# A change to a kernel

A Trainium2 kernel in raw Bass. Each change is traced through the code before it is run; then its result is given, and at the end why.

## The inputs

From the reference program:

~~~python
D_MODEL = 1024
BATCH = 1
SEQ = 256
DEPTH = 2
FOX_HEADS = 8
FOX_HEAD_DIM = 64
FOX_WIDTH = FOX_HEADS * FOX_HEAD_DIM
Q_BLOCK = 128
CONV_CHANNELS = D_MODEL // 2
CONV_WIDTH = 31
MLSTM_HEADS = 8
MLSTM_HEAD_DIM = 128
MLSTM_WIDTH = MLSTM_HEADS * MLSTM_HEAD_DIM
MLSTM_CONV_WIDTH = 4
MLSTM_CHUNK = 64
D_FF = 2816
N_EXPERTS = 8
TOP_K = 2
D_FF_EXPERT = 3584
EPS = 1e-6
IN0_WIDTH = 3 * FOX_WIDTH + FOX_HEADS + 2 * CONV_CHANNELS
IN1_WIDTH = 3 * MLSTM_WIDTH + 2 * MLSTM_HEADS
kernel_name = "fox_conformer_mlstm_moe_hybrid"
_drawn_inputs = setup_inputs
def setup_inputs(seed: int = 0) -> dict:
    key = jax.random.key(seed)
    ks = iter(jax.random.split(key, 32))
    def nrm(shape, scale):
        return jax.random.normal(next(ks), shape, jnp.float32) * scale
    def gain(n):
        return 1.0 + nrm((n,), 0.02)
    D = D_MODEL
    return {
        "x": nrm((BATCH, SEQ, D), 1.0),
        "l0_norm1_g": gain(D),
        "l0_w_in": nrm((D, IN0_WIDTH), D ** -0.5),
        "l0_b_f": 2.0 + nrm((FOX_HEADS,), 0.5),
        "l0_dw_w": nrm((CONV_WIDTH, CONV_CHANNELS), CONV_WIDTH ** -0.5),
        "l0_dw_b": nrm((CONV_CHANNELS,), 0.02),
        "l0_cln_g": gain(CONV_CHANNELS),
        "l0_cln_b": nrm((CONV_CHANNELS,), 0.02),
        "l0_w_out": nrm((FOX_WIDTH + CONV_CHANNELS, D), (FOX_WIDTH + CONV_CHANNELS) ** -0.5),
        "l0_norm2_g": gain(D),
        "l0_w_gate": nrm((D, D_FF), D ** -0.5),
        "l0_w_up": nrm((D, D_FF), D ** -0.5),
        "l0_w_down": nrm((D_FF, D), D_FF ** -0.5),
        "l1_norm1_g": gain(D),
        "l1_w_in": nrm((D, IN1_WIDTH), D ** -0.5),
        "l1_b_i": nrm((MLSTM_HEADS,), 0.1),
        "l1_b_f": 3.0 + nrm((MLSTM_HEADS,), 0.5),
        "l1_conv_w": nrm((MLSTM_CONV_WIDTH, MLSTM_WIDTH), MLSTM_CONV_WIDTH ** -0.5),
        "l1_conv_b": nrm((MLSTM_WIDTH,), 0.02),
        "l1_wq_head": nrm((MLSTM_HEADS, MLSTM_HEAD_DIM, MLSTM_HEAD_DIM), MLSTM_HEAD_DIM ** -0.5),
        "l1_wk_head": nrm((MLSTM_HEADS, MLSTM_HEAD_DIM, MLSTM_HEAD_DIM), MLSTM_HEAD_DIM ** -0.5),
        "l1_hnorm_g": gain(MLSTM_WIDTH),
        "l1_w_out": nrm((MLSTM_WIDTH, D), MLSTM_WIDTH ** -0.5),
        "l1_norm2_g": gain(D),
        "l1_router": nrm((D, N_EXPERTS), D ** -0.5),
        "l1_e_gate": nrm((N_EXPERTS, D, D_FF_EXPERT), D ** -0.5),
        "l1_e_up": nrm((N_EXPERTS, D, D_FF_EXPERT), D ** -0.5),
        "l1_e_down": nrm((N_EXPERTS, D_FF_EXPERT, D), D_FF_EXPERT ** -0.5),
        "final_norm_g": gain(D),
    }
def setup_inputs(seed=0):
    import zlib
    import numpy as np
    out = dict(_drawn_inputs(seed))
    spreads = {}
    factors = {'l1_b_i': 64.0,
     'l1_hnorm_g': 2.86,
     'final_norm_g': 7.426,
     'l0_cln_b': 2.674,
     'l1_norm2_g': 6.124}
    for name, (base, spread) in spreads.items():
        noise = np.random.default_rng([zlib.crc32(name.encode()), seed]).standard_normal(out[name].shape)
        drawn = base * np.exp(spread * noise) if base else spread * noise
        out[name] = __import__('jax').numpy.asarray(drawn.astype(out[name].dtype))
    for name, factor in factors.items():
        out[name] = (out[name] * factor).astype(out[name].dtype)
    return out
~~~

## The kernel

This version passes the check below. Parts that the changes do not touch are left out, as marked.

~~~python
from contextlib import ExitStack
import concourse.bass as bass
from concourse import mybir
ALU = mybir.AluOpType
ACT = mybir.ActivationFunctionType
AX_X = mybir.AxisListType.X
F32 = mybir.dt.float32
F32R = mybir.dt.float32r
I32 = mybir.dt.int32
P = 128
# ... lines 11 to 16 stand in the diff
ARENA = 19200
COLS = 4096
def bass_hybrid_trunk(nc, x, l0_norm1_g, l0_w_in, l0_b_f, l0_dw_w, l0_dw_b, l0_cln_g, l0_cln_b, l0_w_out,
                      l0_norm2_g, l0_w_gate, l0_w_up, l0_w_down, l1_norm1_g, l1_w_in, l1_b_i, l1_b_f,
                      l1_conv_w, l1_conv_b, l1_wq_head, l1_wk_head, l1_hnorm_g, l1_w_out, l1_norm2_g,
                      l1_router, l1_e_gate, l1_e_up, l1_e_down, final_norm_g, out):
    _, T, D = x.shape
    TT = T // P
    KD = D // P
    H = l0_b_f.shape[0]
    DH = 64
# ... lines 28 to 31 left out
    TAPS1 = l1_conv_w.shape[0]
    DFF = l0_w_gate.shape[1]
    NF = DFF // P
    NE, _, DFE = l1_e_gate.shape
    GROUPS = DFE // TILE
    CPG = TILE // P
# ... lines 38 to 40 left out
    def wide(w, c0, n):
        return w[:, c0:c0 + n].rearrange("(k p) n -> p k n", p=P)
    front = []
    for c0 in (3 * FW + H, 3 * FW + H + CC, 0, FW, 2 * FW):
        front.append([(wide(l0_w_in, c0, TILE), 0, TILE)])
    for half in range(2):
        front.append([(wide(l0_w_out, half * TILE, TILE), 0, TILE)])
    PAIRS = DFF // 256
    for p in range(PAIRS):
        front.append([(wide(l0_w_gate, p * 256, 256), 0, 256), (wide(l0_w_up, p * 256, 256), KD * 256, 256)])
    DOWNS = -(-NF // 4)
# ... lines 52 to 58 stand in the diff
        front.append([(wide(l1_w_out, half * TILE, TILE), 0, TILE)])
    T_GLU, T_Q, T_K, T_V, T_OUT0, T_PAIR = 0, 2, 3, 4, 5, 7
    T_DOWN = T_PAIR + PAIRS
# ... lines 62 to 74 stand in the diff
        arena_at = nc.sbuf_base
        arena = sb("arena", [P, ARENA])
        class Phase:
            def __init__(self):
                self.at = 0
            def __call__(self, name, shape, dt=F32):
                words = 1
                for n in shape[1:]:
                    words *= n
                t = nc.alloc_sbuf_tensor_at(name, shape, dt, offset=arena_at + 4 * self.at)
                self.at += words
                assert self.at <= ARENA, name
# ... lines 87 to 92 stand in the diff
        ch_mean = layers("ch_mean", [P, P])
        mask_qk = layers("mask_qk", [P, P])
        mask_kq = layers("mask_kq", [P, P])
        neg_sel = layers("neg_sel", [H, H, P])
# ... lines 97 to 101 left out
        prm = sb("prm", [P, P])
        dww = layers("dww", [P, P])
        wf = layers("wf", [P, KD, H])
        wif = layers("wif", [P, KD, 2 * H])
        wr = sb("wr", [P, KD, NE])
        bf0 = sb("bf0", [P, H])
        bif1 = sb("bif1", [P, 2 * H])
# ... lines 109 to 115 left out
        def region(start, *dims):
            n = 1
            for d in dims:
                n *= d
            v = work[:, start:start + n]
            if len(dims) == 2:
                v = v.rearrange("p (a b) -> p a b", a=dims[0])
            if len(dims) == 3:
                v = v.rearrange("p (a b c) -> p a b c", a=dims[0], b=dims[1])
            return v
# ... lines 126 to 131 left out
        lnc = region(5240, NC4, T)
        lnsq = region(6264, NC4, T)
        catT = region(7288, KD, T)
        probs = region(9336, 2, 3 * P)
        probsT = region(10104, 2, 3 * P)
        att = region(10872, TT, FW)
# ... lines 138 to 150 stand in the diff
        wts = region(13096, 2, 3 * P)
        num = region(0, TT, H, P + 1)
# ... lines 153 to 159 stand in the diff
        x_lo = moe("x_lo", [P, KD, CAP], F32R)
        h_hi = moe("h_hi", [P, 2, TILE], F32R)
        h_lo = moe("h_lo", [P, 2, TILE], F32R)
        ye = moe("ye", [P, D])
# ... lines 164 to 170 left out
        ps = [ctx.enter_context(nc.psum_tensor(f"bank{b}", [P, 512], F32)) for b in range(8)]
        G_NORM = [0, 8, 16, 24]
        C_DWB, C_CLNG, C_CLNB, C_CB1, C_HN, C_CW1 = 32, 36, 40, 44, 52, 60
# ... lines 174 to 177 left out
        def S3(i):
            return small[:, i, :].rearrange("p (t h) -> p t h", t=TT)
        landed = [sem(f"landed{i}") for i in range(RING)]
        tiles_used = sem("tiles_used")
# ... lines 182 to 192 left out
        sq_done = sem("sq_done")
        var_ready = sem("var_ready")
        rstd_ready = sem("rstd_ready")
        xn_ready = sem("xn_ready")
# ... lines 197 to 202 stand in the diff
        logf_ready = sem("logf_ready")
        cum_ready = sem("cum_ready")
        cum_copied = sem("cum_copied")
        cumT_ready = sem("cumT_ready")
# ... lines 207 to 227 left out
        pT_copied = sem("pT_copied")
        pv_ready = sem("pv_ready")
        att_ready = sem("att_ready")
        attT_ready = sem("attT_ready")
# ... lines 232 to 240 stand in the diff
        conv1_tap = sem("conv1_tap")
        uT_ready = sem("uT_ready")
        v1_ready = sem("v1_ready")
        v1_copied = sem("v1_copied")
        o1_ready = sem("o1_ready")
        og_ready = sem("og_ready")
# ... lines 247 to 293 left out
        ye_act = sem("ye_act")
        y_done = sem("y_done")
        y_added = sem("y_added")
        moe_done = sem("moe_done")
# ... lines 298 to 304 stand in the diff
        landed_at = []
        for t, parts in enumerate(front):
            slot_count[slot(t)] += 16 * len(parts)
            landed_at.append(slot_count[slot(t)])
# ... lines 309 to 313 left out
        order.append((2, GROUPS - 1))
        def expert_tile(q, n):
            j = q * NT + n
            s = (FRONT + j) % RING
# ... lines 318 to 323 stand in the diff
            for t in range(TT):
                sp.dma_start(xres[:, t, :], x[0, t * P:(t + 1) * P, :]).then_inc(x_in, 16)
            for dst, w in ((wf, wide(l0_w_in, 3 * FW, H)), (wif, wide(l1_w_in, 3 * D, 2 * H)), (wr, wide(l1_router, 0, NE))):
                sp.dma_start(dst[:, :, :], w).then_inc(small_in, 16)
# ... lines 328 to 335 stand in the diff
                    sp.dma_start(dst, src).then_inc(landed[slot(t)], 16)
            def load_expert(pair, q, e):
# ... lines 338 to 345 stand in the diff
                    if kind < 2:
                        src = row[:, g * TILE:(g + 1) * TILE]
                    else:
                        src = row[g * TILE:(g + 1) * TILE, :]
                    k = src.shape[0] // P
                    sp.dma_start(ring[:, s, :].rearrange("p (k n) -> p k n", k=k),
                                 src.rearrange("(k p) n -> p k n", p=P)).then_inc(landed[s], 16)
# ... lines 353 to 355 left out
            sp.wait_ge(flag_ready, 1)
# ... lines 357 to 362 left out
            for t in range(TT):
                sp.wait_ge(fin_ready, t + 1)
                sp.dma_start(out[0, t * P:(t + 1) * P, :], xn[:, t, :]).then_inc(stored, 16)
            sp.wait_ge(stored, 16 * TT)
        @block.gpsimd
        def _(pool):
            pool.memset(ident[:, :], 0.0).then_inc(pool_chain, 1)
# ... lines 370 to 407 left out
        def _(act):
# ... lines 409 to 420 left out
            act.dma_start(bif1[:, 0:H], l1_b_i.partition_broadcast(P)).then_inc(small_in, 16)
            act.dma_start(bif1[:, H:2 * H], l1_b_f.partition_broadcast(P)).then_inc(small_in, 16)
            def norm_squares(i):
# ... lines 424 to 429 left out
                for t in range(TT):
                    act.activation(xn[:, t, :], xres[:, t, :], ACT.Square,
                                   accum_out=ss[:, 0, t:t + 1]).then_inc(sq_done, 1)
            def norm_gains(i):
                for b in (0, 2):
                    act.wait_ge(xT_ready, 4 * i + b + 1)
# ... lines 436 to 441 stand in the diff
                act.wait_ge(act_chain, i + 1)
                act.activation(S(l), S(e), ACT.Ln, bias=1.0).then_inc(ln_ready, 1)
            norm_squares(0)
            act.wait_ge(prm_ready, 2)
            norm_gains(0)
            log_sigmoid_part(0, 1, 2, 3)
            for c in range(NC4):
                act.wait_ge(glu_ready, c + 1)
                act.activation(glu_sg[:, c, :], ps[1 + c][:, T:2 * T], ACT.Sigmoid).then_inc(sg_ready, 1)
            for c in range(NC4):
                act.wait_ge(qk_ready, c + 1)
                b = (5, 6, 7, 0)[c]
                act.activation(qT0[:, c, :], ps[b][:, 0:T], ACT.Copy, scale=DH ** -0.5).then_inc(qk_copied, 1)
                act.activation(kT0[:, c, :], ps[b][:, T:2 * T], ACT.Copy).then_inc(qk_copied, 1)
            for t in range(TT):
                act.wait_ge(v_ready, t + 1)
                act.activation(v0[:, t, :], ps[1 + t][:, :], ACT.Copy).then_inc(v_copied, 1)
            for h in range(H):
# ... lines 460 to 463 left out
                act.activation(probs[:, h % 2, 0:P], ps[b][:, 0:P], ACT.Exp, bias=S3(5)[:, 0, h:h + 1],
                               accum_out=S3(6)[:, 0, h:h + 1]).then_inc(exp_ready, 1)
                act.activation(probs[:, h % 2, P:3 * P], ps[b][:, P:3 * P], ACT.Exp, bias=S3(5)[:, 1, h:h + 1],
                               accum_out=S3(6)[:, 1, h:h + 1]).then_inc(exp_ready, 1)
# ... lines 468 to 472 left out
            act.wait_ge(ln_scaled, 1)
            for c in range(NC4):
                act.activation(catT[:, NC4 + c, :], conv[:, c, :], ACT.Silu, scale=prm[:, C_CLNG + c:C_CLNG + c + 1],
                               bias=prm[:, C_CLNB + c:C_CLNB + c + 1]).then_inc(convT_ready, 1)
# ... lines 477 to 509 stand in the diff
                act.activation(qT1[:, h, :], ps[b][:, 0:T], ACT.Copy).then_inc(qk1_copied, 1)
                act.activation(kT1[:, h, :], ps[b][:, T:2 * T], ACT.Copy, scale=P ** -0.5).then_inc(qk1_copied, 1)
            act.wait_ge(m_ready, 1)
            act.activation(S(21), S(20), ACT.Exp, scale=-1.0).then_inc(enm_ready, 1)
            def num_copy(h):
                act.wait_ge(num_ready, h + 1)
                act.activation(num[:, :, h, :], ps[5 + h % 2][:, :].rearrange("p (t d) -> p t d", t=TT)[:, :, 0:P + 1],
                               ACT.Copy).then_inc(num_copied, 1)
            for h in range(H):
# ... lines 519 to 521 left out
                act.activation(dec[:, h % 2, 0:2 * P], ps[3 + h % 2][:, 0:2 * P], ACT.Exp,
                               bias=S3(16)[:, 0, h:h + 1]).then_inc(act_chain, 1)
                act.activation(dec[:, h % 2, 2 * P:3 * P], ps[3 + h % 2][:, 2 * P:3 * P], ACT.Exp,
                               bias=S3(16)[:, 1, h:h + 1]).then_inc(dec_ready, 1)
# ... lines 526 to 531 left out
            for b in (0, 2):
                act.wait_ge(hcT_ready, b + 1)
                for k in (2 * b, 2 * b + 1):
                    act.activation(catT1[:, k, :], ps[4 + b][:, (k % 2) * T:(k % 2 + 1) * T], ACT.Copy,
                                   scale=prm[:, C_HN + k:C_HN + k + 1]).then_inc(hcT_act, 1)
            norm_squares(3)
            act.wait_ge(xn_ready, 8)
# ... lines 539 to 542 left out
            def expert(pair, q):
                def count(sem, n, per):
                    act.wait_ge(sem, pair * (2 * per) + (q * per + n))
                def hi(u):
                    s, at = expert_tile(q, u // 2)
                    if u % 2 == 0:
                        act.wait_ge(landed[s], pair * PER_PAIR + at)
                    count(split_used, u + 1, 2 * NT)
                    act.activation(w_hi[:, u % SPLITS, :], half_tile(s, u % 2), ACT.Copy).then_inc(hi_ready, 1)
# ... lines 552 to 585 left out
        def _(dve):
            links = [0]
            def link(ins):
                links[0] += 1
                ins.then_inc(dve_chain, 1)
                dve.wait_ge(dve_chain, links[0])
            def bc(ap, n):
                return ap.unsqueeze(2).broadcast_to([ap.shape[0], ap.shape[1], n])
            def both(ap):
                return ap.unsqueeze(1).broadcast_to([ap.shape[0], TT, ap.shape[1]])
            def norm_scale(i):
                dve.wait_ge(sq_done, 2 * i + 2)
                dve.tensor_scalar(ss[:, 1, :], ss[:, 0, :], 1.0 / D, EPS, ALU.mult, ALU.add).then_inc(var_ready, 1)
# ... lines 599 to 601 left out
                for t in range(TT):
                    dve.tensor_scalar(xn[:, t, :], xres[:, t, :], ss[:, 2, t:t + 1], None, ALU.mult).then_inc(xn_ready, 1)
            def norm_gains(i):
                for b in (1, 3):
                    dve.wait_ge(xT_ready, 4 * i + b + 1)
# ... lines 607 to 612 stand in the diff
                    half, t = n // 2, n % 2
                    v = xres[:, t, half * 512:(half + 1) * 512]
                    dve.tensor_tensor(v, v, ps[banks[n]][:, :], ALU.add).then_inc(res_added, 1)
            def neg_abs(i, z, az):
                dve.scalar_tensor_tensor(out=S(az), in0=S(z), scalar=-1.0, in1=S(z), op0=ALU.mult,
                                         op1=ALU.min).then_inc(absz_ready, 1)
            def log_f(i, z, l, lf):
                dve.wait_ge(ln_ready, i + 1)
                dve.scalar_tensor_tensor(out=S(lf), in0=S(z), scalar=0.0, in1=S(l), op0=ALU.min,
                                         op1=ALU.subtract).then_inc(logf_ready, 1)
            dve.wait_ge(prm_T, 1)
            dve.tensor_copy(prm[:, 0:N_ROWS1], ps[7][:, 0:N_ROWS1]).then_inc(prm_ready, 1)
# ... lines 625 to 629 left out
            dve.wait_ge(gate_pre, 1)
# ... lines 631 to 633 left out
            def glu(c):
# ... lines 635 to 637 left out
                dve.tensor_tensor(upad[:, c, PAD0:PAD0 + T], ps[1 + c][:, 0:T], glu_sg[:, c, :], ALU.mult).then_inc(u_ready, 1)
            glu(0)
            dve.wait_ge(cum_ready, 1)
            dve.tensor_copy(S(7), ps[0][:, 16:16 + TT * H]).then_inc(cum_copied, 1)
# ... lines 642 to 671 left out
            for h in range(H + 1):
# ... lines 673 to 678 left out
                if h == 5:
                    dve.wait_ge(conv_tap, NC4 * TAPS)
                    dve.wait_ge(ln_mean, 1)
                    dve.tensor_tensor(lnc, conv, ps[3][:, 0:T].unsqueeze(1).broadcast_to([P, NC4, T]),
                                      ALU.subtract).then_inc(lnc_ready, 1)
                if h == 7:
                    dve.wait_ge(ln_var, 1)
                    dve.tensor_scalar(lnvar, ps[4][:, 0:T], EPS, None, ALU.add).then_inc(lnvar_ready, 1)
# ... lines 687 to 690 left out
            dve.tensor_tensor(conv, lnc, lnvar.unsqueeze(1).broadcast_to([P, NC4, T]), ALU.mult).then_inc(ln_scaled, 1)
            dve.wait_ge(pv_ready, H)
            for t in range(TT):
                dve.tensor_tensor(att[:, t, :].rearrange("p (h d) -> p h d", h=H),
                                  ps[1 + t][:, :].rearrange("p (h d) -> p h d", h=H), bc(S3(8)[:, t, :], DH),
                                  ALU.mult).then_inc(att_ready, 1)
            dve.wait_ge(attT_ready, 2)
# ... lines 698 to 727 stand in the diff
            dve.wait_ge(cumT_ready, 2)
            link(dve.tensor_copy(aT[:, :], ps[0][0:H, 128:128 + T]))
            dve.tensor_tensor_scan(GT[:, :], aT[:, :], aT[:, :], 0.0, ALU.max, ALU.max).then_inc(gT_ready, 1)
            dve.wait_ge(gt_back, 1)
            dve.tensor_tensor(S(20), S(15), ps[0][:, 400:400 + TT * H], ALU.add).then_inc(m_ready, 1)
            for h in range(H):
# ... lines 734 to 736 left out
                dve.tensor_tensor(wts[:, h % 2, :], ps[1 + h % 2][:, 0:3 * P], dec[:, h % 2, :], ALU.mult).then_inc(w_ready, 1)
# ... lines 738 to 744 left out
            dve.wait_ge(og_ready, 4)
# ... lines 746 to 748 left out
            dve.tensor_tensor(hc, hc, og, ALU.mult).then_inc(hc_ready, 1)
            dve.wait_ge(hsq_ready, 2)
            link(dve.tensor_reduce(S(31), hsq.rearrange("p t (h d) -> p (t h) d", h=H), AX_X, ALU.add))
            dve.tensor_scalar(S(32), S(31), 1.0 / P, EPS, ALU.mult, ALU.add).then_inc(hvar_ready, 1)
            dve.wait_ge(hrstd_ready, 1)
            dve.wait_ge(hc_ready, 1)
            for t in range(TT):
                v = hc[:, t, :].rearrange("p (h d) -> p h d", h=H)
                dve.tensor_tensor(v, v, bc(S3(33)[:, t, :], P), ALU.mult).then_inc(hn_ready, 1)
# ... lines 758 to 793 left out
            def expert(pair, q, e, r=None):
                def count(sem, n, per):
                    dve.wait_ge(sem, pair * (2 * per) + (q * per + n))
                def lo(u):
                    s, _ = expert_tile(q, u // 2)
                    count(hi_ready, u + 1, 2 * NT)
                    dve.tensor_tensor(w_lo[:, u % SPLITS, :], half_tile(s, u % 2), w_hi[:, u % SPLITS, :].bitcast(F32),
                                      ALU.subtract).then_inc(lo_ready, 1)
# ... lines 802 to 837 left out
                for n in range(4):
                    count(y_done, n + 1, 4)
                    t, half = n // 2, n % 2
# ... lines 841 to 864 left out
        def _(pe):
            def arrived(t):
                pe.wait_ge(landed[slot(t)], landed_at[t])
            def turn(src, ready, i, done, frees=False):
                for b in range(4):
                    for k in (2 * b, 2 * b + 1):
                        for t in range(TT):
                            if b == 0 and k == 0:
                                pe.wait_ge(ready, 2 * i + t + 1)
                            last = pe.transpose(ps[4 + b][:, (k % 2) * T + t * P:(k % 2) * T + (t + 1) * P],
                                                src[:, t, k * P:(k + 1) * P], ident[:, :])
                            if frees and k == 0 and t == 0:
                                last.then_inc(tiles_used, 1)
                    last.then_inc(done, 1)
            def hT_wait(i):
                pe.wait_ge(hT_act, 4 * i + 4)
                pe.wait_ge(hT_dve, 4 * i + 4)
            def feature_major(o, w, c, frees=False):
                for k in range(KD):
                    last = pe.matmul(o, w[:, k, c * P:(c + 1) * P], hT[:, k, :], start=(k == 0), stop=(k == KD - 1))
                    if k == 0 and frees:
                        last.then_inc(tiles_used, 1)
                return last
            def token_major(o, w, t, src=hT, frees=False):
                for k in range(KD):
                    last = pe.matmul(o, src[:, k, t * P:(t + 1) * P], w[:, k, :], start=(k == 0), stop=(k == KD - 1))
                    if k == 0 and frees:
                        last.then_inc(tiles_used, 1)
                return last
# ... lines 894 to 897 left out
            def out_proj(stage, t0, src, banks):
                for n in range(4):
                    half, t = n // 2, n % 2
# ... lines 901 to 916 left out
            for c in range(NC4):
                feature_major(ps[1 + c][:, 0:T], tile(T_GLU, KD, TILE), c)
                feature_major(ps[1 + c][:, T:2 * T], tile(T_GLU + 1, KD, TILE), c,
                              frees=(c == NC4 - 1)).then_inc(glu_ready, 1)
# ... lines 921 to 941 left out
            def scores(h):
                lo, c, b = DH * (h % 2), h // 2, (0, 5)[h % 2]
# ... lines 944 to 960 left out
            def values(h):
                pe.wait_ge(pT_copied, h + 1)
                cols = slice(h * DH, (h + 1) * DH)
# ... lines 964 to 988 left out
            for j in range(FW // P):
                for t in range(TT):
                    last = pe.transpose(ps[(0, 5)[j // 2]][:, (j % 2) * T + t * P:(j % 2) * T + (t + 1) * P],
                                        att[:, t, j * P:(j + 1) * P], ident[:, :])
                if j % 2:
                    last.then_inc(attT_ready, 1)
            pe.wait_ge(attT_copied, 2)
# ... lines 996 to 1058 stand in the diff
            last.then_inc(gt_back, 1)
            arrived(T_QK1)
            w = tile(T_QK1, 2 * H, P)
            pe.wait_ge(v1_copied, 4)
            for h in range(H):
                b = (6, 7, 1, 2)[h % 4]
                pe.wait_ge(uT_ready, h + 1)
                if h == 3:
                    pe.wait_ge(og_ready, 1)
                if h >= 4:
# ... lines 1069 to 1075 stand in the diff
                if h >= 2:
                    pe.wait_ge(w_ready, h - 1)
                last = pe.matmul(s[:, 0:T], kT1[:, h, 0:P], qT1[:, h, :], start=True, stop=True)
                if h == 0:
                    last.then_inc(tiles_used, 1)
# ... lines 1081 to 1084 left out
                pe.matmul(e[:, T:T + P], ident[:, :], mask_kq[:, :], start=False, stop=True).then_inc(ex_ready, 1)
# ... lines 1086 to 1095 left out
            pe.wait_ge(og_ready, 4)
# ... lines 1097 to 1099 left out
                if i >= 1:
                    numerators(i - 1)
            turn(hc, hn_ready, 0, hcT_ready)
            pe.wait_ge(hcT_act, 4)
# ... lines 1104 to 1110 stand in the diff
            cumulate(ps[0][:, 64:64 + 2 * NE], S3(8)).then_inc(split_used, SPLITS - 1)
            pe.matmul(ps[0][:, 96:96 + NE], ones[:, :], S3(8)[:, 0, :], start=True, stop=False)
            pe.matmul(ps[0][:, 96:96 + NE], ones[:, :], S3(8)[:, 1, :], start=False, stop=True).then_inc(pos_ready, 1)
            def expert(pair, q):
# ... lines 1115 to 1131 left out
                for u in range(2 * NT):
# ... lines 1133 to 1150 left out
                    else:
# ... lines 1152 to 1154 left out
                        for kk in range(CPG // 2):
                            f = (u % 2) * (CPG // 2) + kk
                            rows = slice(f * P, (f + 1) * P)
                            first, final = g == 0 and f == 0, g == GROUPS - 1 and f == CPG - 1
# ... lines 1159 to 1173 left out
                for n in range(4):
                    t, half = n // 2, n % 2
# ... lines 1176 to 1195 left out
def kernel(**inputs):
# ... lines 1197 to 1202 left out
    for name in _INS:
        a = _np.ascontiguousarray(inputs[name])
        arrays[f"in_{name}_dram"] = a
        args.append(nc.dram_tensor(f"in_{name}_dram", a.shape, _mybir.dt.from_np(a.dtype), kind="ExternalInput").ap())
# ... lines 1207 to 1210 left out
~~~

## The check

Each version is built for the chip and then run in the instruction-level simulator with its race detector on. The run must end, and the outputs must be finite and agree with the reference within bounds. A version can fail by a data race, a semaphore race, a deadlock, NaN or inf, wrong values, a read of memory that it has not written, or a refusal by the build. The simulator fills memory that was never written with NaN and refuses most reads of bytes that still belong to an earlier tile. The race detector takes semaphore waits and drains, with what follows from them, as order. Queue order serves between TensorE's matmuls and transposes, except in the row-tile case below; on another engine it does not order a compute instruction's write after an earlier compute instruction's read, whatever the distance. It also counts as data races, when nothing orders them, two engines on one PSUM bank and 32-partition quadrant, reads included; two matmuls from different row tiles of one tiling mode into one bank and quadrant; and two Pool instructions in which different Q7 cores both read or both write the same 16 partitions, the cores being counted from each operand's start partition. A wait on an engine's compute instruction covers its earlier compute instructions. Most reads of SBUF or PSUM bytes last written under another tensor's name are refused, padding included.

## Change 1, to the kernel above

~~~diff
--- before.py
+++ after.py
@@ -11,6 +11,7 @@
 EPS = 1e-6
 NEG = -1e30
 CAP = 128
+LAYER_RING = 3
 RING = 6
 SPLITS = 3
 TILE = 512
@@ -52,7 +53,9 @@
     for t in range(DOWNS):
         n = min(4, NF - 4 * t)
         front.append([(l0_w_down[t * 512:t * 512 + n * P, :].rearrange("(k p) n -> p k n", p=P), 0, D)])
-    for c0 in range(0, 3 * D, TILE):
+    for c0 in range(0, D, TILE):
+        front.append([(wide(l1_w_in, c0, 256), 0, 256), (wide(l1_w_in, c0 + 256, 256), KD * 256, 256)])
+    for c0 in range(D, 3 * D, TILE):
         front.append([(wide(l1_w_in, c0, TILE), 0, TILE)])
     front.append([(l1_wq_head.rearrange("h d e -> d h e"), 0, P), (l1_wk_head.rearrange("h d e -> d h e"), H * P, P)])
     for half in range(2):
@@ -62,13 +65,24 @@
     T_U = T_DOWN + DOWNS
     T_V1, T_O1, T_QK1, T_OUT1 = T_U + 2, T_U + 4, T_U + 6, T_U + 7
     FRONT = T_OUT1 + 2
-    assert FRONT == len(front)
+    assert FRONT == len(front) and NF % 2 == 0 and FRONT % RING == LAYER_RING
+    halves = [(t, h) for t in range(T_PAIR, T_QK1) for h in range(2)
+              if t != T_U - 1 or 2 * h < NF - 4 * (DOWNS - 1)]
+    U_DOWN = 2 * PAIRS
+    U_IN1 = U_DOWN + NF // 2
+    HALVES = len(halves)
+    assert HALVES == U_IN1 + 12
+    WHOLE_TILES = T_PAIR + FRONT - T_QK1
     with ExitStack() as ctx:
         def sb(name, shape, dt=F32):
             return ctx.enter_context(nc.sbuf_tensor(name, shape, dt))
         def sem(name):
             return ctx.enter_context(nc.semaphore(name))
+        HALF = COLS // 2
+        ring_at = -(-nc.sbuf_base // 32) * 32
         ring = sb("ring", [P, RING, COLS])
+        assert nc.sbuf_base == ring_at + 4 * RING * COLS
+        l_w = nc.alloc_sbuf_tensor_at("l_w", [P, SPLITS, 2, HALF], F32R, offset=ring_at + 4 * LAYER_RING * COLS)
         xres = sb("xres", [P, TT, D])
         xn = sb("xn", [P, TT, D])
         hT = sb("hT", [P, KD, T])
@@ -87,6 +101,7 @@
                 return t
         layers, moe = Phase(), Phase()
         work = layers("work", [P, 13864])
+        n_lo = layers("n_lo", [P, KD, T], F32R)
         ident = sb("ident", [P, P])
         upper = sb("upper", [P, P])
         ones = sb("ones", [P, P])
@@ -138,13 +153,19 @@
         glu_sg = region(11896, NC4, T)
         lnvar = region(12920, T)
         lnrstd = region(13176, T)
-        hid = region(0, NF, T)
-        dsg = region(NF * T, 4, T)
+        def rounded(name, start, *dims):
+            return nc.alloc_sbuf_tensor_at(name, [P, *dims], F32R, offset=arena_at + 4 * start)
+        hid_hi = rounded("hid_hi", 0, NF, T)
+        hid_lo = rounded("hid_lo", NF * T, NF, T)
+        n_hi0 = rounded("n_hi0", 2 * NF * T, KD, T)
+        dsg = hT[:, 0:4, :].rearrange("p (b a) t -> p b (a t)", b=2)
+        hidf = hT[:, 4:8, :].rearrange("p (b a) t -> p b (a t)", b=2)
         PAD1 = TAPS1 - 1
         upad1 = region(0, KD, T + PAD1)
         uT = region(2072, KD, T)
         qT1 = region(4120, KD, T)
         kT1 = region(6168, KD, T)
+        n_hi1 = rounded("n_hi1", 4120, KD, T)
         v_aug = region(8216, TT, H, P + 1)
         og = region(10280, TT, D)
         dec = region(12328, 2, 3 * P)
@@ -153,7 +174,6 @@
         hc = region(4120, TT, D)
         hsq = region(6168, TT, D)
         catT1 = region(2072, KD, T)
-        HALF = COLS // 2
         w_hi = moe("w_hi", [P, SPLITS, HALF], F32R)
         w_lo = moe("w_lo", [P, SPLITS, HALF], F32R)
         x_hi = moe("x_hi", [P, KD, CAP], F32R)
@@ -197,6 +217,12 @@
         xT_ready = sem("xT_ready")
         hT_act = sem("hT_act")
         hT_dve = sem("hT_dve")
+        nhi_ready = sem("nhi_ready")
+        nlo_ready = sem("nlo_ready")
+        hTf_ready = sem("hTf_ready")
+        lhi_ready = sem("lhi_ready")
+        llo_ready = sem("llo_ready")
+        lsplit_used = sem("lsplit_used")
         gate_pre = sem("gate_pre")
         absz_ready = sem("absz_ready")
         ln_ready = sem("ln_ready")
@@ -232,9 +258,12 @@
         attT_copied = sem("attT_copied")
         proj_ready = sem("proj_ready")
         res_added = sem("res_added")
-        gu_ready = sem("gu_ready")
+        gate_ready = sem("gate_ready")
+        up_ready = sem("up_ready")
         dsg_ready = sem("dsg_ready")
-        hid_ready = sem("hid_ready")
+        hidf_ready = sem("hidf_ready")
+        hidhi_ready = sem("hidhi_ready")
+        hidlo_ready = sem("hidlo_ready")
         pads_ready = sem("pads_ready")
         u1_ready = sem("u1_ready")
         u1_copied = sem("u1_copied")
@@ -298,7 +327,7 @@
         fin_ready = sem("fin_ready")
         stored = sem("stored")
         def slot(t):
-            return t % RING
+            return t if t < RING else t % LAYER_RING
         def tile(t, k, n):
             return ring[:, slot(t), 0:k * n].rearrange("p (k n) -> p k n", k=k)
         slot_count = [0] * RING
@@ -318,6 +347,14 @@
             return s, slot_count[s] + 16 * (j // RING + 1)
         def half_tile(s, h):
             return ring[:, s, h * HALF:(h + 1) * HALF]
+        def wait_split_input(engine, n):
+            t, h = halves[n]
+            if h == 0:
+                engine.wait_ge(landed[slot(t)], landed_at[t])
+            if n < SPLITS:
+                engine.wait_ge(tiles_used, LAYER_RING + n + 1)
+            else:
+                engine.wait_ge(lsplit_used, n - SPLITS + 1)
         block = ctx.enter_context(nc.Block())
         @block.sync
         def _(sp):
@@ -328,8 +365,11 @@
             sp.wait_ge(params_in, 16 * 11)
             sp.wait_ge(small_in, 16 * 6)
             for t, parts in enumerate(front):
-                if t >= RING:
-                    sp.wait_ge(tiles_used, t - RING + 1)
+                last = [s for s in range(t) if slot(s) == slot(t)]
+                if last and T_PAIR <= last[-1] < T_QK1:
+                    sp.wait_ge(llo_ready, sum(s <= last[-1] for s, _ in halves))
+                elif last:
+                    sp.wait_ge(tiles_used, sum(s < T_PAIR or s >= T_QK1 for s in range(last[-1] + 1)))
                 for src, off, n in parts:
                     k = src.shape[1]
                     dst = ring[:, slot(t), off:off + k * n].rearrange("p (k n) -> p k n", k=k)
@@ -338,8 +378,10 @@
                 for n, (kind, g) in enumerate(order):
                     j = q * NT + n
                     s, _ = expert_tile(q, n)
-                    if j < RING:
-                        sp.wait_ge(tiles_used, FRONT + j - RING + 1)
+                    if j < RING - LAYER_RING:
+                        sp.wait_ge(lsplit_used, HALVES)
+                    elif j < RING:
+                        sp.wait_ge(tiles_used, WHOLE_TILES + j - RING + 1)
                     sp.wait_ge(lo_ready, pair * (4 * NT) + (2 * j + 2))
                     w = (l1_e_gate, l1_e_up, l1_e_down)[kind]
                     row = w[bass.ds(e, 1), :, :].rearrange("a r c -> (a r) c")
@@ -436,6 +478,16 @@
                     for k in (2 * b, 2 * b + 1):
                         act.activation(hT[:, k, :], ps[4 + b][:, (k % 2) * T:(k % 2 + 1) * T], ACT.Copy,
                                        scale=prm[:, G_NORM[i] + k:G_NORM[i] + k + 1]).then_inc(hT_act, 1)
+            def norm_hi(i, n_hi):
+                for k in range(KD):
+                    if k % 2 == 0:
+                        act.wait_ge(xT_ready, 4 * i + k // 2 + 1)
+                    act.activation(n_hi[:, k, :], ps[4 + k // 2][:, (k % 2) * T:(k % 2 + 1) * T], ACT.Copy,
+                                   scale=prm[:, G_NORM[i] + k:G_NORM[i] + k + 1]).then_inc(nhi_ready, 1)
+            def hi(n):
+                t, h = halves[n]
+                wait_split_input(act, n)
+                act.activation(l_w[:, n % SPLITS, 0, :], half_tile(slot(t), h), ACT.Copy).then_inc(lhi_ready, 1)
             def log_sigmoid_part(i, az, e, l):
                 act.wait_ge(absz_ready, i + 1)
                 act.activation(S(e), S(az), ACT.Exp).then_inc(act_chain, 1)
@@ -477,33 +529,53 @@
             act.wait_ge(attT_ready, 1)
             act.activation(catT[:, 0:2, :].rearrange("p a b -> p (a b)"), ps[0][:, :], ACT.Copy).then_inc(attT_copied, 1)
             norm_squares(1)
-            norm_gains(1)
-            for c in range(NF):
-                act.wait_ge(gu_ready, c + 1)
-                if c >= 4:
-                    act.wait_ge(hid_ready, c - 3)
-                act.activation(dsg[:, c % 4, :], ps[c % 4][:, 0:T], ACT.Silu).then_inc(dsg_ready, 1)
+            for n in range(SPLITS - 1):
+                hi(n)
+            norm_hi(1, n_hi0)
+            for n in range(U_IN1):
+                hi(n + SPLITS - 1)
+                p = n // 2
+                if n < U_DOWN and n % 2 == 0:
+                    act.wait_ge(gate_ready, p + 1)
+                    if p >= 2:
+                        act.wait_ge(hidf_ready, p - 1)
+                    act.activation(dsg[:, p % 2, :], ps[n % 4][:, :], ACT.Silu).then_inc(dsg_ready, 1)
+                elif n < U_DOWN:
+                    act.wait_ge(hidf_ready, p + 1)
+                    act.activation(hid_hi[:, 2 * p:2 * p + 2, :].rearrange("p a t -> p (a t)"), hidf[:, p % 2, :],
+                                   ACT.Copy).then_inc(hidhi_ready, 1)
             norm_squares(2)
-            norm_gains(2)
+            norm_hi(2, n_hi1)
             act.wait_ge(pads_ready, 2)
-            for c in range(KD // 2):
-                act.wait_ge(u1_ready, c + 1)
-                act.activation(upad1[:, 2 * c:2 * c + 2, PAD1:PAD1 + T],
-                               ps[1 + c][:, :].rearrange("p (a b) -> p a b", a=2), ACT.Copy).then_inc(u1_copied, 1)
-            log_sigmoid_part(1, 11, 12, 13)
-            for n in range(4):
-                act.wait_ge(v1_ready, n + 1)
-                half, t = n // 2, n % 2
-                act.activation(v_aug[:, t, 4 * half:4 * half + 4, 0:P],
-                               ps[(5, 6, 7, 1)[n]][:, :].rearrange("p (h d) -> p h d", h=4), ACT.Copy).then_inc(v1_copied, 1)
-            for c in range(KD):
-                act.wait_ge(conv1_tap, (TAPS1 - 1) * KD + c + 1)
-                act.activation(uT[:, c, :], uT[:, c, :], ACT.Silu,
-                               bias=prm[:, C_CB1 + c:C_CB1 + c + 1]).then_inc(uT_ready, 1)
-            for n in range(4):
-                act.wait_ge(o1_ready, n + 1)
-                half, t = n // 2, n % 2
-                act.activation(og[:, t, half * 512:half * 512 + 512], ps[2 + n][:, :], ACT.Sigmoid).then_inc(og_ready, 1)
+            for n in range(12):
+                if n + SPLITS - 1 < 12:
+                    hi(U_IN1 + n + SPLITS - 1)
+                if n < 4:
+                    act.wait_ge(u1_ready, n + 1)
+                    act.activation(upad1[:, 2 * n:2 * n + 2, PAD1:PAD1 + T],
+                                   ps[1 + n][:, :].rearrange("p (a b) -> p a b", a=2), ACT.Copy).then_inc(u1_copied, 1)
+                if n == 0:
+                    for k in range(KD):
+                        act.activation(hT[:, k, :], ps[4 + k // 2][:, (k % 2) * T:(k % 2 + 1) * T], ACT.Copy,
+                                       scale=prm[:, G_NORM[2] + k:G_NORM[2] + k + 1]).then_inc(hTf_ready, 1)
+                if n == 4:
+                    log_sigmoid_part(1, 11, 12, 13)
+                if n in (5, 7):
+                    for m in (n - 5, n - 4):
+                        act.wait_ge(v1_ready, m + 1)
+                        half, t = m // 2, m % 2
+                        act.activation(v_aug[:, t, 4 * half:4 * half + 4, 0:P],
+                                       ps[(5, 6, 7, 1)[m]][:, :].rearrange("p (h d) -> p h d", h=4), ACT.Copy).then_inc(v1_copied, 1)
+                if n == 8:
+                    for c in range(KD):
+                        act.wait_ge(conv1_tap, (TAPS1 - 1) * KD + c + 1)
+                        act.activation(uT[:, c, :], uT[:, c, :], ACT.Silu,
+                                       bias=prm[:, C_CB1 + c:C_CB1 + c + 1]).then_inc(uT_ready, 1)
+                if n in (9, 11):
+                    for m in (n - 9, n - 8):
+                        act.wait_ge(o1_ready, m + 1)
+                        half, t = m // 2, m % 2
+                        act.activation(og[:, t, half * 512:half * 512 + 512], ps[2 + m][:, :], ACT.Sigmoid).then_inc(og_ready, 1)
             for h in range(H):
                 act.wait_ge(qk1_ready, h + 1)
                 b = (6, 7, 1, 2)[h % 4]
@@ -607,6 +679,17 @@
                     for k in (2 * b, 2 * b + 1):
                         dve.tensor_scalar(hT[:, k, :], ps[4 + b][:, (k % 2) * T:(k % 2 + 1) * T],
                                           prm[:, G_NORM[i] + k:G_NORM[i] + k + 1], None, ALU.mult).then_inc(hT_dve, 1)
+            def norm_lo(i, n_hi):
+                for k in range(KD):
+                    dve.wait_ge(nhi_ready, KD * (i - 1) + k + 1)
+                    dve.scalar_tensor_tensor(out=n_lo[:, k, :], in0=ps[4 + k // 2][:, (k % 2) * T:(k % 2 + 1) * T],
+                                             scalar=prm[:, G_NORM[i] + k:G_NORM[i] + k + 1],
+                                             in1=n_hi[:, k, :].bitcast(F32), op0=ALU.mult, op1=ALU.subtract).then_inc(nlo_ready, 1)
+            def lo(n):
+                t, h = halves[n]
+                dve.wait_ge(lhi_ready, n + 1)
+                dve.tensor_tensor(l_w[:, n % SPLITS, 1, :], half_tile(slot(t), h), l_w[:, n % SPLITS, 0, :].bitcast(F32),
+                                  ALU.subtract).then_inc(llo_ready, 1)
             def add_residual(stage, banks):
                 for n in range(4):
                     dve.wait_ge(proj_ready, 4 * stage + n + 1)
@@ -698,30 +781,51 @@
             dve.tensor_copy(catT[:, 2:4, :].rearrange("p a b -> p (a b)"), ps[5][:, :]).then_inc(attT_copied, 1)
             add_residual(0, (0, 1, 2, 3))
             norm_scale(1)
-            norm_gains(1)
-            for c in range(NF):
-                dve.wait_ge(dsg_ready, c + 1)
-                dve.tensor_tensor(hid[:, c, :], ps[c % 4][:, T:2 * T], dsg[:, c % 4, :], ALU.mult).then_inc(hid_ready, 1)
+            for n in range(SPLITS - 1):
+                lo(n)
+            norm_lo(1, n_hi0)
+            for n in range(U_IN1):
+                lo(n + SPLITS - 1)
+                p = n // 2
+                if n < U_DOWN and n % 2:
+                    dve.wait_ge(up_ready, p + 1)
+                    dve.wait_ge(dsg_ready, p + 1)
+                    if p >= 2:
+                        dve.wait_ge(hidlo_ready, p - 1)
+                    dve.tensor_tensor(hidf[:, p % 2, :], ps[n % 4][:, :], dsg[:, p % 2, :], ALU.mult).then_inc(hidf_ready, 1)
+                elif 0 < n <= U_DOWN:
+                    dve.wait_ge(hidhi_ready, p)
+                    v = slice(2 * p - 2, 2 * p)
+                    dve.tensor_tensor(hid_lo[:, v, :].rearrange("p a t -> p (a t)"), hidf[:, (p - 1) % 2, :],
+                                      hid_hi[:, v, :].bitcast(F32).rearrange("p a t -> p (a t)"), ALU.subtract).then_inc(hidlo_ready, 1)
             add_residual(1, (4, 5, 6, 7))
             norm_scale(2)
-            norm_gains(2)
-            dve.wait_ge(gate_pre, 2)
-            gates = ps[0][:, 0:2 * TT * H].rearrange("p (t g) -> p t g", t=TT)
-            link(dve.tensor_tensor(S3(9), gates[:, :, 0:H], both(bif1[:, 0:H]), ALU.add))
-            link(dve.tensor_tensor(S3(10), gates[:, :, H:2 * H], both(bif1[:, H:2 * H]), ALU.add))
-            neg_abs(1, 10, 11)
-            for c in range(KD // 2):
-                dve.wait_ge(u1_copied, c + 1)
-            for j in range(TAPS1):
-                for c in range(KD):
-                    w = prm[:, C_CW1 + j * KD + c:C_CW1 + j * KD + c + 1]
+            norm_lo(2, n_hi1)
+            def conv1_taps(first, last):
+                for n in range(first, last):
+                    j, c = n // KD, n % KD
+                    w = prm[:, C_CW1 + n:C_CW1 + n + 1]
                     if j == 0:
                         dve.tensor_scalar(uT[:, c, :], upad1[:, c, 0:T], w, None, ALU.mult).then_inc(conv1_tap, 1)
                     else:
                         dve.wait_ge(conv1_tap, KD * (j - 1) + c + 1)
                         dve.scalar_tensor_tensor(out=uT[:, c, :], in0=upad1[:, c, j:j + T], scalar=w,
                                                  in1=uT[:, c, :], op0=ALU.mult, op1=ALU.add).then_inc(conv1_tap, 1)
-            log_f(1, 10, 13, 14)
+            for n in range(12):
+                if n + SPLITS - 1 < 12:
+                    lo(U_IN1 + n + SPLITS - 1)
+                if n == 3:
+                    dve.wait_ge(gate_pre, 2)
+                    gates = ps[0][:, 0:2 * TT * H].rearrange("p (t g) -> p t g", t=TT)
+                    link(dve.tensor_tensor(S3(9), gates[:, :, 0:H], both(bif1[:, 0:H]), ALU.add))
+                    link(dve.tensor_tensor(S3(10), gates[:, :, H:2 * H], both(bif1[:, H:2 * H]), ALU.add))
+                    neg_abs(1, 10, 11)
+                    for c in range(KD // 2):
+                        dve.wait_ge(u1_copied, c + 1)
+                if 4 <= n < 8:
+                    conv1_taps(KD * TAPS1 * (n - 4) // 4, KD * TAPS1 * (n - 3) // 4)
+                if n == 5:
+                    log_f(1, 10, 13, 14)
             dve.wait_ge(cum_ready, 2)
             link(dve.tensor_copy(S(15), ps[0][:, 64:64 + TT * H]))
             dve.tensor_tensor(S(16), S(9), S(15), ALU.subtract).then_inc(cum_copied, 1)
@@ -996,63 +1100,85 @@
             pe.wait_ge(convT_ready, NC4)
             out_proj(0, T_OUT0, catT, (0, 1, 2, 3))
             turn(xn, xn_ready, 1, xT_ready, frees=True)
-            hT_wait(1)
-            for c in range(NF):
-                t = T_PAIR + c // 2
-                if c % 2 == 0:
-                    arrived(t)
-                if c >= 4:
-                    pe.wait_ge(hid_ready, c - 3)
-                w = tile(t, 2 * KD, 256)
-                feature_major(ps[c % 4][:, 0:T], w[:, 0:KD, :], c % 2, frees=(c % 2 == 0 and c > 0))
-                feature_major(ps[c % 4][:, T:2 * T], w[:, KD:2 * KD, :], c % 2).then_inc(gu_ready, 1)
-            for f in range(NF):
-                if f % 4 == 0:
-                    arrived(T_DOWN + f // 4)
-                pe.wait_ge(hid_ready, f + 1)
-                w = tile(T_DOWN + f // 4, 4, D)
-                for n in range(4):
-                    half, t = n // 2, n % 2
-                    last = pe.matmul(ps[4 + n][:, :], hid[:, f, t * P:(t + 1) * P], w[:, f % 4, half * 512:(half + 1) * 512],
-                                     start=(f == 0), stop=(f == NF - 1))
-                    if f % 4 == 0 and n == 0:
-                        last.then_inc(tiles_used, 1)
-                    if f == NF - 1:
+            def three(o, aw, start, stop):
+                (a, b) = aw
+                first = pe.matmul(o, a[0], b[0], start=start, stop=False)
+                pe.matmul(o, a[0], b[1], start=False, stop=False)
+                return first, pe.matmul(o, a[1], b[0], start=False, stop=stop)
+            def norm_chunk(i, k):
+                pe.wait_ge(nlo_ready, KD * (i - 1) + k + 1)
+            def half_feature(n, o, n_hi, norm=None):
+                w = [l_w[:, n % SPLITS, part, :].rearrange("p (k n) -> p k n", k=KD) for part in range(2)]
+                pe.wait_ge(llo_ready, n + 1)
+                for c in range(2):
+                    for k in range(KD):
+                        if norm and c == 0:
+                            norm_chunk(norm, k)
+                        cols = slice(c * P, (c + 1) * P)
+                        first, last = three(o[:, c * T:(c + 1) * T], ([v[:, k, cols] for v in w], [n_hi[:, k, :], n_lo[:, k, :]]),
+                                            k == 0, k == KD - 1)
+                        if n > 0 and c == 0 and k == 0:
+                            first.then_inc(lsplit_used, 1)
+                return last
+            for n in range(U_DOWN):
+                if n >= 4:
+                    if n % 2 == 0:
+                        pe.wait_ge(dsg_ready, n // 2 - 1)
+                    else:
+                        pe.wait_ge(hidf_ready, n // 2 - 1)
+                half_feature(n, ps[n % 4], n_hi0, 1 if n == 0 else None).then_inc((gate_ready, up_ready)[n % 2], 1)
+            for n in range(U_DOWN, U_IN1):
+                pe.wait_ge(hidlo_ready, n - U_DOWN + 1)
+                pe.wait_ge(llo_ready, n + 1)
+                w = [l_w[:, n % SPLITS, part, :].rearrange("p (k n) -> p k n", k=2) for part in range(2)]
+                for m in range(4):
+                    half, t = m // 2, m % 2
+                    for kk in range(2):
+                        f = 2 * (n - U_DOWN) + kk
+                        cols = slice(half * 512, (half + 1) * 512)
+                        first, last = three(ps[4 + m][:, :], ([v[:, f, t * P:(t + 1) * P] for v in (hid_hi, hid_lo)],
+                                                              [v[:, kk, cols] for v in w]), f == 0, f == NF - 1)
+                        if m == 0 and kk == 0:
+                            first.then_inc(lsplit_used, 1)
+                    if n == U_IN1 - 1:
                         last.then_inc(proj_ready, 1)
-            turn(xn, xn_ready, 2, xT_ready, frees=True)
-            hT_wait(2)
-            token_major(ps[0][:, 0:2 * H], wif, 0)
-            token_major(ps[0][:, 2 * H:4 * H], wif, 1).then_inc(gate_pre, 1)
-            for c in range(KD):
-                if c % 4 == 0:
-                    arrived(T_U + c // 4)
-                last = feature_major(ps[1 + c // 2][:, (c % 2) * T:(c % 2 + 1) * T], tile(T_U + c // 4, KD, TILE), c % 4,
-                                     frees=(c == 4))
-                if c % 2:
-                    last.then_inc(u1_ready, 1)
-            for n in range(4):
-                half, t = n // 2, n % 2
-                if t == 0:
-                    arrived(T_V1 + half)
-                if n == 3:
-                    pe.wait_ge(u1_copied, 1)
-                token_major(ps[(5, 6, 7, 1)[n]][:, :], tile(T_V1 + half, KD, TILE), t, frees=(t == 0)).then_inc(v1_ready, 1)
+            turn(xn, xn_ready, 2, xT_ready)
+            for c in range(KD // 2):
+                half_feature(U_IN1 + c, ps[1 + c], n_hi1, 2 if c == 0 else None).then_inc(u1_ready, 1)
+                if c == 1:
+                    pe.wait_ge(hTf_ready, KD)
+                    token_major(ps[0][:, 0:2 * H], wif, 0)
+                    token_major(ps[0][:, 2 * H:4 * H], wif, 1).then_inc(gate_pre, 1)
+            def half_tokens(n, banks, ready):
+                w = [l_w[:, n % SPLITS, part, :].rearrange("p (k n) -> p k n", k=KD // 2) for part in range(2)]
+                pe.wait_ge(llo_ready, n + 1)
+                h = halves[n][1]
+                for t in range(TT):
+                    for kk in range(KD // 2):
+                        k = h * (KD // 2) + kk
+                        first, last = three(ps[banks[t]][:, :], ([v[:, k, t * P:(t + 1) * P] for v in (n_hi1, n_lo)],
+                                                                 [v[:, kk, :] for v in w]), k == 0, k == KD - 1)
+                        if t == 0 and kk == 0:
+                            first.then_inc(lsplit_used, 1)
+                    if h == 1:
+                        last.then_inc(ready, 1)
+            half_tokens(U_IN1 + 4, (5, 6), v1_ready)
+            half_tokens(U_IN1 + 5, (5, 6), v1_ready)
+            pe.wait_ge(u1_copied, 1)
+            half_tokens(U_IN1 + 6, (7, 1), v1_ready)
+            half_tokens(U_IN1 + 7, (7, 1), v1_ready)
             pe.wait_ge(logf_ready, 2)
             cumulate(ps[0][:, 64:64 + 2 * H], S3(14)).then_inc(cum_ready, 1)
-            for n in range(4):
-                half, t = n // 2, n % 2
-                if t == 0:
-                    arrived(T_O1 + half)
-                if n == 0:
-                    pe.wait_ge(u1_copied, 4)
-                if n == 3:
-                    pe.wait_ge(v1_copied, 1)
-                token_major(ps[2 + n][:, :], tile(T_O1 + half, KD, TILE), t, frees=(t == 0)).then_inc(o1_ready, 1)
-                if n == 1:
-                    pe.wait_ge(cum_copied, 2)
-                    for tt in range(TT):
-                        last = pe.transpose(ps[0][0:H, P + tt * P:P + (tt + 1) * P], S3(16)[:, tt, :], ident[:, :])
-                    last.then_inc(cumT_ready, 1)
+            pe.wait_ge(u1_copied, 4)
+            half_tokens(U_IN1 + 8, (2, 3), o1_ready)
+            half_tokens(U_IN1 + 9, (2, 3), o1_ready)
+            pe.wait_ge(cum_copied, 2)
+            for tt in range(TT):
+                last = pe.transpose(ps[0][0:H, P + tt * P:P + (tt + 1) * P], S3(16)[:, tt, :], ident[:, :])
+            last.then_inc(cumT_ready, 1)
+            pe.wait_ge(v1_copied, 1)
+            half_tokens(U_IN1 + 10, (4, 5), o1_ready)
+            half_tokens(U_IN1 + 11, (4, 5), o1_ready)
             pe.wait_ge(gT_ready, 1)
             for t in range(TT):
                 last = pe.transpose(ps[0][:, 400 + t * H:400 + (t + 1) * H], GT[:, t * P:(t + 1) * P], ident[0:H, 0:H])
@@ -1069,7 +1195,7 @@
                     pe.wait_ge(qk1_copied, 2 * (h - 3))
                 last = pe.matmul(ps[b][:, 0:T], w[:, h, :], uT[:, h, :], start=True, stop=True)
                 if h == 0:
-                    last.then_inc(tiles_used, 1)
+                    last.then_inc(lsplit_used, 1)
                 pe.matmul(ps[b][:, T:2 * T], w[:, H + h, :], uT[:, h, :], start=True, stop=True).then_inc(qk1_ready, 1)
             def decay_and_scores(h):
                 s, e = ps[1 + h % 2], ps[3 + h % 2]
@@ -1104,7 +1230,7 @@
             pe.wait_ge(hcT_dve, 4)
             out_proj(2, T_OUT1, catT1, (0, 1, 2, 3))
             turn(xn, xn_ready, 3, xT_ready, frees=True)
-            hT_wait(3)
+            hT_wait(1)
             token_major(ps[0][:, 0:NE], wr, 0)
             token_major(ps[0][:, NE:2 * NE], wr, 1).then_inc(logits_ready, 1)
             pe.wait_ge(mask_ready, 1)
~~~

### Trace

1. Hunks in order.
   - Constants: `LAYER_RING = 3`.
   - `front`: the two u tiles of `l1_w_in` become two 256-column halves each.
   - Half list: `halves`, `U_DOWN`, `U_IN1`, `HALVES`, `WHOLE_TILES`; `l_w` (F32R) is laid over ring slots 3 to 5.
   - Arena: `n_lo`, `hid_hi`, `hid_lo`, `n_hi0`, `n_hi1`; `dsg` and `hidf` become views of `hT`.
   - Semaphores: the nhi, nlo, hTf, lhi, llo, lsplit, gate, up and hid families.
   - `slot`, the SP waits, `wait_split_input`.
   - ACT: `norm_hi`, `hi`, and new loops for the FFN and the layer 1 input projections.
   - DVE: `norm_lo`, `lo`, and the matching loops, with conv taps in quarters.
   - PE: `three`, `half_feature`, the down loop, `half_tokens`; `tiles_used` gives way to `lsplit_used` in places; `hT_wait(1)`.

2. Constants. PAIRS = 11, NF = 22, DOWNS = 6, so T_DOWN = 18, T_U = 24, T_QK1 = 30, FRONT = 33, and 33 % 6 = 3 meets the assert. The halves are 22 + 11 (tile 23 has only h = 0) + 12 = 45; U_DOWN = 22, U_IN1 = 33, HALVES = 45. WHOLE_TILES = 7 + 33 - 30 = 10. The asserts hold. `l_w` takes 3·2·2048 = 12288 words, exactly three slots, and part s lies on slot 3+s.

3. Does a DMA overwrite a ring tile still being read? t = 9 goes to slot 0, last user tile 6, and waits `tiles_used` 7, which comes with `turn(..., 1, ..., frees=True)`. t = 10 goes to slot 1 after tile 7 and waits `llo_ready` 2. `lo` waits `lhi_ready`, so the ACT read is covered too. Expert j = 0..2 use slots 3 to 5 behind `lsplit_used` 45; j = 3 wants tile 30 freed, 10+3-6+1 = 8, and j = 5 wants 10. The counts agree with seven layer 0 increments, then the one in `decay_and_scores`, one in `out_proj` (its line is left out) and one in turn 3.

4. Is `l_w` reused too early? PE raises `lsplit_used` at n = 1..21 in `half_feature` (21), at 22..32 in the down loop (32), at 33..44 (44), and at the first q/k matmul (45). `hi(n)` waits n-2, raised by matmul n-2, so half n-3 is finished. For n = 0, 1, 2 it waits `tiles_used` 4, 5, 6, freeing tiles 3, 4, 5 in the slots underneath. Closed by `engine.wait_ge(lsplit_used, n - SPLITS + 1)`.

5. FFN deadlock? ACT trip 1: `hi(3)` waits `lsplit_used` 1, PE n = 1, which needs `llo_ready` 2 from before the loop. Only then does ACT wait `hidf_ready` 1, which DVE gives in its trip 1 after `lo(3)`. Middle, n = 5: `hi(7)` waits 5; PE n = 5 waits `hidf_ready` 1, long given. Last, n = 32: `hi(34)` waits 32, raised in the last down half. No cycle shows.

6. Layer 1 deadlock? ACT trip 0 runs `hi(35)` (waits 33), copies u, and writes `hT`; PE waits `hTf_ready` 8 only after its second u half. ACT trip 4 waits `absz_ready`, given in DVE trip 3 after `lo(38)`, whose `hi(38)` is in ACT trip 3. Trip 9: `hi(44)` waits 42, raised before PE waits `cum_copied`. Every chain drains.

7. FFN banks. PE n = 4 rewrites bank 0 after `dsg_ready` 1; n = 5 rewrites bank 1 after `hidf_ready` 1. Gates use even banks, read by ACT, and ups use odd banks, read by DVE. There the engines stay in different banks.

8. How do ACT and DVE share banks 4 to 7 in the norms? `norm_hi` reads `ps[4 + k // 2]` for k = 0..7 on ACT, and waits only `if k % 2 == 0`, on `xT_ready`. `norm_lo` reads the same `ps[4 + k // 2]` on DVE, after `nhi_ready` KD·(i-1)+k+1.
   - k = 0: ACT reads bank 4, columns 0:256, and raises `nhi_ready` to 1.
   - DVE passes `wait_ge(nhi_ready, 1)` and reads bank 4, columns 0:256.
   - ACT has already gone on to k = 1: bank 4, columns 256:512, no wait at all.

9. Does any line order those two reads? ACT k = 1 would need a wait on `nlo_ready` 1; only PE waits on `nlo_ready`. DVE k = 0 would need `nhi_ready` 2; it asks for 1. So ACT k = 1 and DVE k = 0 meet on all four quadrants of bank 4. The Trainium skill's PSUM page says that ScalarE and VectorE reading one bank and quadrant together raise `PSUM_COLLISION`, disjoint columns included. The check counts reads as well. The pattern repeats for k = 2/3, 4/5, 6/7 and again at i = 2. The removed pair of `norm_gains` calls split the banks, ACT `(0, 2)` against DVE `(1, 3)`; the new pair does not.

10. Could earlier work hold DVE back until ACT is done? DVE runs `lo(0)` and `lo(1)` first, but these wait only on `lhi_ready` 1 and 2, both raised before `norm_hi(1)`. After them nothing stands between DVE and k = 0. At i = 2, DVE enters `norm_lo` straight from `norm_scale(2)`. The finding stands.

11. The later re-read of banks 4 to 7 for `hT` on ACT: it follows `u1_ready` 1, and PE's first u half waits every `nlo_ready` chunk, so that one is ordered after DVE.

12. Arena: `n_hi0` covers 11264 to 13312, and `n_hi1` covers 4120 to 6168 over `hid_hi` and `hid_lo`, written after turn 2, which PE issues after the down matmuls. `kT1` and `qT1` come after `qk1_ready`, past the last `n_hi1` read. `hid_lo` now covers the `v_aug` bytes 8216 to 10280; the lines that set its column P are left out, so that stays open. The arena sum cannot be formed, since some lines are missing.

13. Operands: `norm_lo` has one PSUM tensor, one SBUF tensor and a pointer scalar, which the PSUM page's one-PSUM-input rule permits. `lo` has two SBUF inputs starting at partition 0. Matmul pairs are F32R on both sides.

14. Weighing: the unordered ACT and DVE reads of bank 4 are met at the start of the layer 0 FFN norm, and no line in any schedule orders them. The `v_aug` column is only possible, and later. The forecast is a data race, as a PSUM bank conflict.

Verdict before the run: it fails with a data race (chance of passing: 5 in 100).

### Result

The version failed with a data race.

~~~text
PsumBankConflict: PSUM bank conflict (core 0): DVE READ(bank4) and the earlier Activation READ(bank4) both use PSUM bank 4, partitions 0-31, and nothing orders them: the earlier instruction is Activation instruction #65 and engine DVE is only synchronized with Activation instructions through #64.
Prior Instruction I-921 : ACT Activation out=[dt.float32r@n_hi0_66_set+256:[[2048, 128], [1, 256]]] in=[dt.float32@bank4_set+256:[[512, 128], [1, 256]], 0, dt.float32@prm_set+9:[[128, 128], [1, 1]], 0] func=ActivationFunctionType.Copy  update:S[nhi_ready]++1
Current Instruction I-2741 : DVE TensorScalarPtr wait:S[nhi_ready]>=1 out=[dt.float32r@n_lo_51_set:[[2048, 128], [1, 256]]] in=[dt.float32@bank4_set:[[512, 128], [1, 256]], dt.float32@prm_set+8:[[128, 128], [1, 1]], dt.float32@n_hi0_66_set:[[2048, 128], [1, 256]]] op0=AluOpType.mult reverse0=False op1=AluOpType.subtract reverse1=False apply_transpose=False is_tensor_scalar_addr=False is_scalar_tensor_tensor=True is_tensor_tensor_scan=False negate_second_output=False  update:S[nlo_ready]++1
~~~

## Trying a fix

Steps 8 and 9 found this fault. Activation #65 is the k = 1 copy (`n_hi0`+256, bank4+256); DVE I-2741 is k = 0, whose `nhi_ready` >= 1 covers only #64. The wait must count both copies of a bank, inside `norm_lo`, which serves both calls.

~~~diff
--- before.py
+++ after.py
@@ -682,5 +682,5 @@
             def norm_lo(i, n_hi):
                 for k in range(KD):
-                    dve.wait_ge(nhi_ready, KD * (i - 1) + k + 1)
+                    dve.wait_ge(nhi_ready, KD * (i - 1) + 2 * (k // 2) + 2)
                     dve.scalar_tensor_tensor(out=n_lo[:, k, :], in0=ps[4 + k // 2][:, (k % 2) * T:(k % 2 + 1) * T],
                                              scalar=prm[:, G_NORM[i] + k:G_NORM[i] + k + 1],
~~~

The waits become 2, 2, 4, 4, 6, 6, 8, 8, and 8 higher at i = 2, so DVE enters a bank after both ACT reads of it. `norm_hi` waits on nothing from DVE, so no cycle arises, and the total stays 16. ACT returns to banks 4 to 7 only after `u1_ready`, behind every `nlo_ready`. What remains is a fault hidden so far, above all the `v_aug` column under `hid_lo`, whose writer is left out; a pass is more likely. Chance of passing: 83 in 100.

The patched version passed the check.

The run confirms that the later wait orders both reads of each bank; the patched version was not run on a chip. The patch cures the fault and gives up only the overlap of ACT and DVE within one bank; different banks still overlap. One phrase of the forecast is false, "only after `u1_ready`": after i = 1, ACT returns in `norm_hi(2)`, behind `xT_ready`. The `v_aug` risk was a guess at left-out lines.

## Why change 1 failed

By the Trainium skill's PSUM page and the check alike, two engines on one bank and quadrant need an order, reads and disjoint columns included. Before the change, `norm_gains` kept ACT on `(0, 2)` and DVE on `(1, 3)`. A chip is exposed too: the page measured overlapping ScalarE and VectorE reads raising the error, mostly with wrong data. Whether these overlap depends on timing.

The trace in hindsight. Steps 8 and 9 decided it, and step 10 rightly found no line that holds DVE back. Step 12 writes "bytes" where 8216 to 10280 are offsets in 4-byte words. Recounted, the 45 halves, `lsplit_used` 21 + 11 + 12 + 1 = 45, and the `tiles_used` targets 8 and 10 hold.

Step 3 rested partly on left-out lines for its seven layer 0 increments and the one in `out_proj`. Step 12 left `v_aug` column P and the arena sum open. The patched version keeps both unchanged, so the check accepts them: the build found space, and no unwritten or foreign bytes were refused. The freedom from deadlock argued in steps 5 and 6 also agrees with that pass.

To carry over. When two engines access the same PSUM bank and 32-partition quadrant piece by piece behind a per-piece semaphore, check that every access of one is ordered against every access of the other, reads included. A wait for the piece consumed leaves the first engine's next access there unordered. Either the second engine waits for the first one's last access, or the first waits for the second before it goes on.
